# A change to a kernel

A Trainium2 kernel in raw Bass. Each change is traced through the code before it is run; then its result is given, and at the end why.

## The inputs

From the reference program:

~~~python
D_MODEL = 1024
BATCH = 1
SEQ = 1024
DEPTH = 1
DEC_BATCH = 8
DEC_SEQ = 1
PAST_LEN = 2048
PAGE_SIZE = 128
N_HEADS = 8
KV_HEADS = 2
HEADS_PER_GROUP = N_HEADS // KV_HEADS
HEAD_DIM = 64
Q_DIM = N_HEADS * HEAD_DIM
KV_DIM = KV_HEADS * HEAD_DIM
CMP_LEN = 32
CMP_STRIDE = 16
CMP_HID = 2 * HEAD_DIM
SEL_LEN = 64
N_SEL_BLOCKS = 16
WINDOW = 512
Q_BLOCK = 128
GM_GROUPS = 4
GM_CHUNK = 128
GM_DIM = D_MODEL // 2
GM_GROUP_DIM = GM_DIM // GM_GROUPS
D_FF = -(-8 * D_MODEL // (3 * 256)) * 256
PLE_DIM = 256
N_BUCKETS = 32
MAX_DISTANCE = 128
EPS = 1e-6
NEG_INF = -1e30
FORCE_SCORE = 1e6
IN_DIM = Q_DIM + 6 * KV_DIM + 3 * N_HEADS + 2 * GM_DIM + 2 * D_MODEL
kernel_name = 'nsa_gmlp_parallel_hybrid_step'
~~~

The reference program's inputs, by name, type and shape:

~~~text
x_prompt: float32 [1, 1024, 1024]
x_sample: float32 [8, 1, 1024]
cache_cmp_kv: float32 [1, 160, 128, 2, 2, 64]
cache_slc_kv: float32 [1, 160, 128, 2, 2, 64]
state_win_kv: float32 [1, 8, 512, 2, 2, 64]
page_table: int32 [8, 16]
p_prompt: float32 [1, 1, 1024, 256]
p_sample: float32 [1, 8, 1, 256]
rel_bias: float32 [32, 8]
ln_mix_pre: float32 [1, 1024]
w_in: float32 [1, 1024, 4376]
cmp_pe_k: float32 [1, 32, 64]
cmp_w1_k: float32 [1, 2048, 128]
cmp_w2_k: float32 [1, 128, 64]
cmp_pe_v: float32 [1, 32, 64]
cmp_w1_v: float32 [1, 2048, 128]
cmp_w2_v: float32 [1, 128, 64]
gm_ln_g: float32 [1, 512]
gm_ln_b: float32 [1, 512]
gm_ws: float32 [1, 4, 128, 128]
gm_bs: float32 [1, 4, 128]
w_branch_nsa: float32 [1, 512, 1024]
w_branch_gm: float32 [1, 512, 1024]
w_out: float32 [1, 1024, 1024]
ln_mix_post: float32 [1, 1024]
ln_ffn_pre: float32 [1, 1024]
w_ffn_gate: float32 [1, 1024, 2816]
w_ffn_up: float32 [1, 1024, 2816]
w_ffn_down: float32 [1, 2816, 1024]
ln_ffn_post: float32 [1, 1024]
w_ple: float32 [1, 256, 1024]
w_ple_gate: float32 [1, 1024, 1024]
ln_ple_post: float32 [1, 1024]
~~~

## The kernel

This version passes the check below. Parts that the changes do not touch are left out, as marked.

~~~python
import itertools
from contextlib import ExitStack
import concourse.bass as bass
from concourse import mybir
F32 = mybir.dt.float32
F32R = mybir.dt.float32r
I32 = mybir.dt.int32
ALU = mybir.AluOpType
ACT = mybir.ActivationFunctionType
AX = mybir.AxisListType.X
P = 128
D = 1024
# ... lines 13 to 47 left out
class Stage:
# ... lines 49 to 53 left out
    def sems(self, names):
        new = [self.k.nc.alloc_semaphore(f"{self.name}_{n}") for n in names.split()]
        self.mine += new
        return new
# ... lines 58 to 64 left out
def build(nc, g, out, scratch, kept):
    with ExitStack() as ctx:
# ... lines 67 to 96 left out
        k.ident = sb("ident", [P, P])
# ... lines 98 to 112 left out
        k.QZ = sb("QZ", [P, 2, 2, 2, P], F32R)
# ... lines 114 to 179 left out
def load_x(k):
    nc, g = k.nc, k.g
    with Stage(k, "load") as st:
# ... lines 183 to 185 left out
        x_in = st.sems(" ".join(f"x_in_{t}" for t in range(9)))
        gains_turned, gains_out, near_in, repeated, row_done, row_out, pid_done, eye_in, const_in, ones_set, transposed, copied_even, copied_odd, rel_in, rel_sub, pid_in, pid_mul, squared = st.sems(
# ... lines 188 to 202 left out
        def _(sp):
            sp.dma_start(k.ident[:], g["eye"]).then_inc(eye_in, 16)
# ... lines 205 to 216 left out
            sp.dma_start(k.scratch.rearrange("h n -> (h n)").rearrange("(a p x) -> p a x", p=P, x=384),
                         row.unsqueeze(1).to_broadcast([P, H, 384])).then_inc(k.rows_stored, 16)
# ... lines 219 to 221 left out
        def _(act):
            act.dma_start(k.relb[0:32, :], g["rel_bias"]).then_inc(rel_in, 16)
            act.dma_start(far, g["rel_bias"][31:32, :].to_broadcast([32, H])).then_inc(rel_in, 16)
# ... lines 225 to 238 left out
        def _(pe):
            pe.wait_ge(eye_in, 16)
            for t in range(9):
# ... lines 242 to 245 left out
                for c in range(DC):
                    last = nc.tensor.transpose(ps[:, t % 3, c * P:c * P + m], xtok[0:m, t, c * P:(c + 1) * P],
                                               k.ident[0:m, 0:m])
# ... lines 249 to 255 left out
                if t == 6:
                    pe.wait_ge(const_in, 80)
                    pe.wait_ge(pid_mul, 4)
                    nc.tensor.transpose(tb[:, 0, 16:56], rows, k.ident[0:40, 0:40]).then_inc(gains_turned, 1)
        @block.vector
        def _(dve):
# ... lines 262 to 265 left out
            nc.vector.tensor_copy(spread, k.ident[0:16, 0:16].unsqueeze(2).to_broadcast([16, 16, 8])).then_inc(pid_mul, 1)
# ... lines 267 to 270 left out
            nc.vector.tensor_scalar(RB.rearrange("p (r h) -> p r h", h=H), k.relb[:].unsqueeze(1).to_broadcast([33, 16, H]), -1.0, None,
# ... lines 272 to 275 left out
            for t in range(0, 9, 2):
                m = P if t < TT else B
                if t == 4:
                    dve.wait_ge(pid_mul, 3)
                    dve.wait_ge(pid_done, 1)
                    nc.vector.scalar_tensor_tensor(out=k.pid[:], in0=tb[:, 0, 0:B], scalar=8.0, in1=sixteenth_f.to_broadcast([P, B]),
# ... lines 282 to 297 left out
class SquareSum:
    def __init__(self, k, st):
        self.k = k
        self.go, self.squared, self.summed = st.sems("ssq_go ssq_squared ssq_summed")
# ... lines 302 to 314 left out
def norm_stage(k, name, src, residual=None, onto=None, spill=False, known=False):
    nc = k.nc
    with Stage(k, name) as st:
        ps = st.psum("ps", [P, NT, 512])
        squared, summed, mean, inverse, root, scaled, added_pool, added, spilled = st.sems(
# ... lines 320 to 386 left out
class NormSplit:
    def __init__(self, k, st, gain, rstd):
        self.k, self.gain, self.rstd = k, gain, rstd
        self.scaled, self.hi_done, self.lo_done = st.sems("h_scaled h_hi h_lo")
# ... lines 391 to 410 left out
class GainSplit:
    def __init__(self, k, st, gain, src):
        self.k, self.gain, self.src = k, gain, src
        self.hi_done, self.lo_done = st.sems("h_hi h_lo")
# ... lines 415 to 429 left out
def row_spread(k, flat, rs):
    for t in range(9):
        m = P if t < TT else B
        x = k.nc.tensor.transpose(flat[:, t * P:t * P + m], rs[0:m, t:t + 1].to_broadcast([m, P]), k.ident[0:m, 0:m])
    return x
class RowRoot:
    def __init__(self, k, st, name):
        self.k = k
        self.rs = k.tiny[:, 0:9]
        self.cleared, self.mean, self.inverse, self.rooted = st.sems(" ".join(f"{name}_{x}" for x in ("cleared", "mean", "inverse", "rooted")))
# ... lines 440 to 473 left out
def project(k):
    nc, g, out, w = k.nc, k.g, k.out, k.g["w_in"]
    NG = 4
    with Stage(k, "proj") as st:
        acc = st.psum("acc", [P, 2, NT, 512])
        tp = st.psum("tp", [P, 2, 512])
        mm_done, acc_free, acted, tr_done, tp_free, hi_done, split_done, split_half, inverse, rooted, spilled, samples_copied = st.sems(
            "mm_done acc_free acted tr_done tp_free hi_done split_done split_half inverse rooted spilled samples_copied")
        gm_in, w_turned, w_masked, stats, norm, v_ready, biased, gated, smp_t, smp, v_stored = st.sems(
# ... lines 483 to 518 left out
        def _(sp):
            sp.dma_start(k.kept, k.Z[:, 13104:21360]).then_inc(spilled, 16)
            for j, (kind, i) in enumerate(tiles):
# ... lines 522 to 531 left out
                if j == 6:
                    sp.wait_ge(spilled, 16)
                    sp.wait_ge(h.lo_done, DC)
                    sp.dma_start(gb, g["gm_ln_g"].to_broadcast([P, GM])).then_inc(gm_in, 16)
                    sp.dma_start(bb, g["gm_ln_b"].to_broadcast([P, GM])).then_inc(gm_in, 16)
                    sp.dma_start(wraw, g["gm_ws"].rearrange("(g t) s -> t g s", g=NG)).then_inc(gm_in, 16)
                    sp.dma_start(upper, g["upper"]).then_inc(gm_in, 16)
                    sp.dma_start(bs, g["gm_bs"].rearrange("g t -> (g t)").unsqueeze(0).to_broadcast([P, 512])
                                 .rearrange("p (g t) -> p g t", g=NG)).then_inc(gm_in, 16)
                    sp.dma_start(w00, g["gm_ws"].rearrange("(g t) s -> g t s", g=NG)[:, 0, 0].unsqueeze(0).to_broadcast([P, NG]),
# ... lines 542 to 586 left out
        def _(pe):
            def turn(x):
# ... lines 589 to 594 left out
                for q in range(3):
                    pe.wait_ge(tp_free, n + q - 1)
                    bank = (n + q) % 2
                    if q < 2:
                        for t in range(4):
                            last = nc.tensor.transpose(tp[:, bank, t * P:t * P + m], tmp[0:m, (4 * q + t) * P:(4 * q + t + 1) * P],
                                                       k.ident[0:m, 0:m])
                    else:
                        last = nc.tensor.transpose(tp[0:B, bank, 0:m], tmp[0:m, T:N], k.ident[0:m, 0:m])
                    last.then_inc(tr_done, 1)
            def spread():
                pe.wait_ge(rooted, 1)
                for q in range(3):
                    if q == 2:
                        pe.wait_ge(tp_free, 1)
                    if q < 2:
                        for t in range(4):
                            last = nc.tensor.transpose(tp[:, q, t * P:(t + 1) * P], rs[:, 4 * q + t:4 * q + t + 1].to_broadcast([P, P]),
                                                       k.ident[:])
                    else:
                        last = nc.tensor.transpose(tp[:, 0, 0:B], rs[0:B, TT:TT + 1].to_broadcast([B, P]), k.ident[0:B, 0:B])
                    last.then_inc(tr_done, 1)
            for u, x in enumerate(users):
                kind, i = x
                if kind == "gm":
# ... lines 620 to 628 left out
                    if i == 0:
                        for q in range(NG):
                            last = nc.tensor.transpose(tp[:, 1, q * B:(q + 1) * B], k.vtok[0:B, TT, q * P:(q + 1) * P],
                                                       k.ident[0:B, 0:B])
# ... lines 633 to 648 left out
                if x == ("u", 1):
                    pe.wait_ge(gm_in, 96)
                    pe.wait_ge(tp_free, 3 + 3 * len(turned))
                    for q in range(NG):
                        last = nc.tensor.transpose(tp[:, 0, q * P:(q + 1) * P], wraw[:, q, :], k.ident[:])
# ... lines 654 to 705 left out
        def _(dve):
# ... lines 707 to 724 left out
            def mixed(u):
                i = users[u][1]
                dve.wait_ge(mm_done, u + 1)
                nc.vector.tensor_tensor(mix[:, i % 2, :].rearrange("p (c t) -> p c t", c=TT),
                                        acc[:, u % 2].rearrange("p n w -> p (n w)")[:, 0:T].rearrange("p (c t) -> p c t", c=TT),
                                        bs[:, i, :].unsqueeze(1).to_broadcast([P, TT, P]), ALU.add).then_inc(acc_free, 1)
# ... lines 731 to 760 left out
            nc.vector.tensor_tensor(wT, tp[:, 0, :].rearrange("p (g t) -> p g t", g=NG),
                                    upper.unsqueeze(1).to_broadcast([P, NG, P]), ALU.mult).then_inc(w_masked, 1)
# ... lines 763 to 769 left out
            for a, b, m in ((0, TT, P), (TT, 9, B)):
                v = k.vtok[0:m, a:b, :]
                nc.vector.tensor_tensor(v, v, gb[0:m, :].unsqueeze(1).to_broadcast([m, b - a, GM]), ALU.mult).then_inc(stats, 1)
            dve.wait_ge(stats, 30)
            evacuate(at["u", 3])
            nc.vector.tensor_tensor(k.vtok[:, 0:TT, :], k.vtok[:, 0:TT, :], bb.unsqueeze(1).to_broadcast([P, TT, GM]),
# ... lines 776 to 808 left out
def compress(k):
    nc, g = k.nc, k.g
    with Stage(k, "cmp") as st:
# ... lines 812 to 814 left out
        w1_hi, w1_lo, tp_hi, regrouped_k, regrouped_v, w2_in, w2_cleared, pe_copied, tr_done, tp_copied, pre_done, silu_done, kv_done, kv_copied, vc_cleared = st.sems(
# ... lines 816 to 860 left out
        def _(pe):
            def turn(s, i):
                n = rows[s]
                for q in range(4 * i, 4 * i + 4):
# ... lines 865 to 869 left out
                    for j in range(4):
                        f = (j % 2) * 1024 + (2 * (q % 4) + j // 2) * P
                        last = nc.tensor.transpose(tp[:, q % 4, j * P:j * P + n], src[0:n, f:f + P], k.ident[0:n, 0:n])
# ... lines 873 to 995 left out
    out = [(k.sel[0:33, 0:128], oh[:, 0:128]),
           (k.sel[0:33, 128:256].rearrange("q (r p) -> q r p", r=16),
            oh[:, OH_SLC:OH_ALL].rearrange("q (r p) -> q r p", r=16)[:, :, 120:128]),
           (k.sel[0:33, 256:384].rearrange("q (r n) -> q r n", r=4),
            oh[:, OH_WIN:OH_SLC].rearrange("q (r n) -> q r n", r=4)[:, :, 96:128]),
           (k.sel[0:NCS, 384:417], g["overlap"]), (k.sel[0:64, 420:484], g["same_group"]),
           (k.sel[0:24, 484:492], g["head_of"]), (k.sel[0:24, 492:495], g["branch_of"])]
    return out
def gather_past(k, pool, b):
    pool.indirect_dma_start(out=k.past[b], out_offset=None, in_=k.g["cache_slc_kv"],
                            in_offset=bass.IndirectOffsetOnAxis(ap=k.pid[:, b:b + 1], axis=0)).then_inc(k.gathered[b], 16)
def sample_attention(k):
    nc, g = k.nc, k.g
    R = B * H
    with Stage(k, "smp") as st:
        tp = st.psum("tp", [P, 2, 512])
        sc = st.psum("sc", [P, 5, 512])
        misc = st.psum("misc", [P, 512])
        win_in = st.sems(" ".join(f"win_in_{j}" for j in range(4)))
        nb_in, cmp_set, bc_set, edge, keys_hi, keys_lo, keys_lo1, before_in, cleared, placed, qs_placed, q_ready, wide, gate_rows, gp_turned, group_out, scored_cmp, negated, exped_cmp, inverted_cmp, scaled, turned_cmp, turned_out, imp1, imp1_out, imp, imp_out, ranked, spread, mask_out, gates_done, gates_out, new_done, new_out = st.sems(
            "nb_in cmp_set bc_set edge keys_hi keys_lo keys_lo1 before_in cleared placed qs_placed q_ready wide gate_rows gp_turned group_out scored_cmp negated exped_cmp inverted_cmp scaled turned_cmp turned_out "
            "imp1 imp1_out imp imp_out ranked spread mask_out gates_done gates_out new_done new_out")
        win_done, turned, act_copied, dve_copied, self_done, scored, minimum, win_min, exped, selves, totals, pv_done, o_part, o_turned, o_done, zeroed = st.sems(
            "win_done turned act_copied dve_copied self_done scored minimum win_min exped selves totals pv_done o_part o_turned o_done zeroed")
        past = [x.rearrange("p (r f) -> p r f", r=16) for x in k.past]
        GW = k.CW[:].rearrange("p (j r f) -> p j r f", j=4, r=4)
        kT = [k.W[:].rearrange("p a c m -> p (a c m)").rearrange("p (j n) -> p j n", j=4),
              k.E[:, 2304:4352].rearrange("p (j n) -> p j n", j=4)]
        c = k.sel
        ohc, ohs, ohw = c[0:33, 0:128], c[0:33, 128:256].rearrange("q (r p) -> q r p", r=16), c[0:33, 256:384].rearrange(
            "q (r n) -> q r n", r=4)
        OV, G64, head_of, branch_of = c[0:NCS, 384:417], c[0:64, 420:484], c[0:24, 484:492], c[0:24, 492:495]
        e = k.E[:, 4352:5632]
        padded = e[:, 0:1152]
        QM = e[:, 0:256].rearrange("p (b x) -> p b x", b=B)
        LG = e[0:24, 256:512].rearrange("p (b x) -> p b x", b=B)
        SPREAD = e[0:64, 512:768].rearrange("p (b x) -> p b x", b=B)
        SAMPLE = e[0:B, 768:1024].rearrange("p (b x) -> p b x", b=B)
        RBP = e[0:33, 1024:1152].rearrange("p (j x) -> p j x", j=4)
        PCT = e[0:NCS, 1152:1216]
        on = [k.ONr[:, N * i:N * i + 1024] for i in range(4)]
        PA, PB, PW = on[0], on[1], on[2][:, 0:512]
        VR = on[2][:, 512:1024].rearrange("p (i v f) -> p i v f", i=2, v=2)
        PT = on[3][:, 0:640].rearrange("p (c j h) -> p c j h", c=20, j=4)
        GP4 = on[3][0:64, 640:896].rearrange("p (q m) -> p q m", q=4)
        MASK = on[3][:, 640:896].rearrange("p (i n) -> p i n", i=2)
        OH = on[3][:, 896:1024]
        at = [0]
        def room(words, rows=R):
            a = at[0]
            at[0] += words
            return on[0][0:rows, a:a + words]
        QS, relb64 = room(576, P), room(64, 33)
        S, IM, SC, cnt, MQ, MF, quarter, row, nmc, lc, lic, GP = (room(128)[:, 0:NCS], room(33), room(44), room(8), room(8), room(33),
                                                                  room(4), room(3), room(1), room(1), room(1), room(64))
        before = on[1][0:R, 592:856]
        LGR = on[1][0:24, 528:592]
        C1, C2 = (on[1][0:R, 264 * i:264 * i + 264].rearrange("p (j i) -> p j i", j=8) for i in range(2))
        nm, selfs, lay, total, F = (k.tiny[:, a:b] for a, b in ((0, 2), (2, 4), (4, 10), (10, 12), (12, 14)))
        gates = k.tiny2[:, 0:6].rearrange("p (i r) -> p i r", i=2)
        vnew = k.kvtok[0:B, TT, :].rearrange("p (r s f) -> p r s f", r=3, s=2)[:, 1:3, 1, :]
        units = [[(q, j) for pair in ((0,), (1,), (2,), (3,)) for j in pair for q in range(2)] + [(q, j) for q in range(2, 5) for j in range(4)]
                 for i in range(2)]
        units[0] = [(0, 0), (0, 1), (1, 0), (1, 1), (0, 2), (1, 2), (0, 3), (1, 3)] + units[0][8:]
        uses, copier, counts = [], {}, {"act": 0, "dve": 0}
        for i in range(2):
            for q, j in units[i]:
                uses.append(("keys", i, q, j))
            for x in (4, 0, 1, 2, 3):
                uses.append(("p", i, x, 0))
        for n, u in enumerate(uses):
            who = "act" if u[0] == "keys" and (n < 8 or u[3] % 2 == 0) else "dve"
# ... lines 1068 to 1073 stand in the diff
        block = st.block()
        @block.sync
        def _(sp):
            for q in range(4):
                a = (1 + 8 * q) * NSEL
                sp.dma_start(before[16 * q:16 * q + 16], g["before"][:, a:a + 8 * NSEL].to_broadcast([16, 8 * NSEL])).then_inc(before_in, 16)
            for b in range(B):
                if b == 4:
                    sp.wait_ge(pv_done, 1)
                sp.dma_start(GW[:, b % 4], g["state_win_kv"][b, :, :].rearrange("(n r) f -> n r f", r=4)).then_inc(win_in[b % 4], 16)
            sp.wait_ge(k.rows_stored, 16)
            sp.wait_ge(scored, 10)
            shifted = k.scratch.rearrange("h n -> (h n)")[127:127 + P * 3071].rearrange("(i w) -> i w", w=3071)
            for h in range(H):
                sp.dma_start(k.NB[:, h, :], shifted[:, 384 * h:384 * h + 256]).then_inc(nb_in, 16)
            for b in (6, 7):
                sp.wait_ge(k.gathered[b], 16)
            for c in range(4):
                sp.dma_start(k.Q[:, c, 0:T], k.q_spill[:, c, :]).then_inc(k.q_back, 16)
            for spill, x in zip(k.og_spill, (k.OG[:, :, 0:T], k.OG[:, :, T:N])):
                sp.dma_start(x, spill).then_inc(k.og_back, 16)
            sp.wait_ge(nb_in, 16 * H)
        @block.gpsimd
        def _(pool):
            gather_past(k, pool, 5)
            for b in (6, 7):
                pool.wait_ge(pv_done, 1)
                gather_past(k, pool, b)
            for b in range(B):
                pool.wait_ge(k.gathered[b], 16)
            pool.wait_ge(win_done, 2)
            pool.wait_ge(keys_hi, 1)
            nc.gpsimd.tensor_tensor(k.KL[g0_], k.KT[g0_, :, 0:T], k.KH[g0_, 0].bitcast(F32), ALU.subtract).then_inc(keys_lo, 1)
            pool.wait_ge(pv_done, 2)
            nc.gpsimd.memset(k.BC[:, :, 0:48], 0.0).then_inc(bc_set, 1)
            nc.gpsimd.memset(k.BC[:, :, 63:119], -NEG).then_inc(bc_set, 1)
            pool.wait_ge(nb_in, 16 * H)
            nc.gpsimd.tensor_copy(k.BC[:, :, 48:63], k.NB[:, :, 16:256].rearrange("p h (m x) -> p h m x", x=16)[:, :, :, 15]).then_inc(bc_set, 1)
            pool.wait_ge(bc_set, 3)
            pool.wait_ge(keys_lo, 1)
        def tp_bank(pe, u):
            n = uses.index(u)
            if n >= 2:
                wait_copied(pe, uses[n - 2])
            return tp[:, n % 2, :]
        @block.tensor
        def _(pe):
            def keys(i, q, j):
                if q == 0:
                    pe.wait_ge(k.gathered[4 * i + j], 16)
# ... lines 1124 to 1129 stand in the diff
                last.then_inc(turned, 1)
            def scores(i, q):
                for j in range(4):
                    wait_copied(pe, ("keys", i, q, j))
                if i:
                    pe.wait_ge(exped, 3)
                for j in range(4):
                    nc.tensor.matmul(sc[32 * j:32 * j + 32, q, :], QM[:, 4 * i + j, :], kT[q % 2][:, j, :], start=True, stop=False)
                if q < 4:
                    near = sc[:, q, :].rearrange("p (r n) -> p r n", r=4)[:, :, 120:128]
                    last = nc.tensor.matmul(near, RBP, ohs[:, 4 * q:4 * q + 4, :], start=False, stop=True)
                else:
                    near = sc[:, q, :].rearrange("p (r n) -> p r n", r=4)[:, :, 96:128]
                    last = nc.tensor.matmul(near, RBP, ohw, start=False, stop=True)
                last.then_inc(scored, 1)
            def self_scores(i):
                pe.wait_ge(zeroed, 1)
                if i:
                    pe.wait_ge(o_done, 2)
                for kv in range(2):
                    for j in range(4):
                        b = 4 * i + j
                        nc.tensor.matmul(misc[32 * j:32 * j + 32, 384 + kv:385 + kv], QM[:, b, :], k.KT[:, kv, T + b:T + b + 1],
                                         start=True, stop=False)
                    last = nc.tensor.matmul(misc[:, 384 + kv:385 + kv], RBP, ohc[:, NCS:P], start=False, stop=True)
                last.then_inc(self_done, 1)
            def compressed_values(i):
                for j in range(4):
                    b = 4 * i + j
                    nc.tensor.matmul(misc[32 * j:32 * j + H, 256:384], PCT[:, b * H:(b + 1) * H], k.VC[0:NCS, b, :], start=True, stop=True)
# ... lines 1160 to 1165 stand in the diff
                last.then_inc(turned, 1)
            def values(i, x):
                wait_copied(pe, ("p", i, x, 0))
                for y in range(4):
                    for j in range(4):
                        rhs = past[4 * i + j][:, 4 * x + y, P:2 * P] if x < 4 else GW[:, j, y, P:2 * P]
                        a = 0 if x < 4 else P
                        last = nc.tensor.matmul(misc[32 * j:32 * j + H, a:a + P], PT[:, 4 * x + y, j, :], rhs,
                                                start=(x in (0, 4) and y == 0), stop=(x in (3, 4) and y == 3))
                if x == 4:
                    last.then_inc(win_done, 1)
                if x == 3:
                    last.then_inc(pv_done, 1)
            def finish(i):
                compressed_values(i)
                turn_p(i, 4)
                for x in (4, 0, 1, 2, 3):
                    if x != 3:
                        turn_p(i, (x + 1) % 5)
# ... lines 1185 to 1190 stand in the diff
                nc.tensor.matmul(sc[0:R, 2, 0:NCS], QS[:, b * R:(b + 1) * R], k.KC[:, b, 0:NCS], start=(b == 0), stop=False)
            nc.tensor.matmul(sc[0:R, 2, 0:NCS], relb64, ohc[:, 0:NCS], start=False, stop=True).then_inc(scored_cmp, 1)
            pe.wait_ge(wide, 7)
            pe.wait_ge(gate_rows, 2)
            pe.wait_ge(q_ready, 2)
            nc.tensor.matmul(sc[0:R, 3, 0:3], LGR, branch_of, start=True, stop=True)
            for i in range(2):
                last = nc.tensor.matmul(sc[:, 3, 8 + 3 * i:11 + 3 * i], LG[:, 4 * i:4 * i + 4, :], branch_of, start=True, stop=True)
            last.then_inc(gates_done, 1)
            for i in range(2):
                for v in range(2):
                    a = 256 * i + P * v
                    last = nc.tensor.matmul(sc[:, 4, a:a + P], SAMPLE[:, 4 * i:4 * i + 4, :], vnew[:, v, :], start=True, stop=True)
            last.then_inc(new_done, 1)
            nc.tensor.transpose(sc[0:R, 1, 0:R], GP, k.ident[0:R, 0:R]).then_inc(gp_turned, 1)
            keys(0, 0, 0)
            keys(0, 0, 1)
            pe.wait_ge(scaled, 1)
            nc.tensor.transpose(sc[0:NCS, 0, 0:R], S, k.ident[0:R, 0:R]).then_inc(turned_cmp, 1)
            keys(0, 1, 0)
            pe.wait_ge(turned_out, 1)
            pe.wait_ge(gates_out, 2)
            nc.tensor.matmul(sc[0:R, 3, 64:64 + NSEL], PCT, OV, start=True, stop=True).then_inc(imp1, 1)
            pe.wait_ge(imp1_out, 3)
            nc.tensor.matmul(sc[0:R, 2, 0:NSEL], GP, IM, start=True, stop=True)
            for q in range(4):
                last = nc.tensor.matmul(sc[0:R, 2, 36:44], GP4[:, q, :], IM[:, 1 + 8 * q:9 + 8 * q], start=(q == 0), stop=(q == 3))
            last.then_inc(imp, 1)
            keys(0, 1, 1)
            keys(0, 0, 2)
            keys(0, 1, 2)
            self_scores(0)
            pe.wait_ge(ranked, 6)
            pe.wait_ge(group_out, 1)
            for i in range(2):
                last = nc.tensor.matmul(sc[:, 3, P + 32 * i:P + 32 * i + 32], SPREAD[:, 4 * i:4 * i + 4, :], MF[:, 0:32],
                                        start=True, stop=True)
            last.then_inc(spread, 1)
            keys(0, 0, 3)
            keys(0, 1, 3)
            pe.wait_ge(imp_out, 1)
            pe.wait_ge(mask_out, 1)
            pe.wait_ge(new_out, 1)
            for i in range(2):
                if i:
                    for q, j in units[i][0:8]:
                        keys(i, q, j)
                    self_scores(i)
                for q in range(5):
                    scores(i, q)
                    if q < 3:
                        for j in range(4):
                            keys(i, q + 2, j)
                finish(i)
        def copy_keys(eng, copy, done, i, q, j):
            u = ("keys", i, q, j)
            eng.wait_ge(turned, uses.index(u) + 1)
            if 5 * i + q >= 2:
                eng.wait_ge(scored, 5 * i + q - 1)
            if i and q < 2:
                eng.wait_ge(scored, 5)
            copy(kT[q % 2][:, j, :], tp[:, uses.index(u) % 2, :]).then_inc(done, 1)
        @block.scalar
        def _(act):
            def copy(dst, src):
                return nc.scalar.activation(dst, src, ACT.Copy)
            def keys_here(i, some):
                for q, j in some:
                    if copier[("keys", i, q, j)][0] == "act":
                        copy_keys(act, copy, act_copied, i, q, j)
            act.wait_ge(cleared, 2)
            for i in range(2):
                own = slice(i * HD, (i + 1) * HD)
                nc.scalar.activation(QM[own, :, 4 * i:4 * i + 4], k.QS8[own].rearrange("p c b -> p b c"), ACT.Copy,
                                     scale=-1.0).then_inc(q_ready, 1)
            nc.scalar.activation(SAMPLE[:, :, 0:H], k.ident[0:B, 0:B].unsqueeze(2).to_broadcast([B, B, H]), ACT.Copy).then_inc(wide, 1)
            nc.scalar.activation(RBP[:, :, 0:H], k.relb[:].unsqueeze(1).to_broadcast([33, 4, H]), ACT.Copy, scale=-1.0).then_inc(wide, 1)
            act.wait_ge(k.sel_in, 7 * 16)
            own = G64.rearrange("p (m x) -> p m x", x=4)[:, :, 0]
            nc.scalar.activation(GP.rearrange("p (q m) -> p q m", q=4), own.unsqueeze(1).to_broadcast([R, 4, 16]), ACT.Copy).then_inc(wide, 1)
            for q in range(4):
                nc.scalar.activation(GP4[:, q, 16 * q:16 * q + 16], own, ACT.Copy).then_inc(wide, 1)
            act.wait_ge(negated, 1)
            nc.scalar.activation(S, sc[0:R, 2, 0:NCS], ACT.Exp, bias=nmc, accum_out=lc).then_inc(exped_cmp, 1)
            act.wait_ge(new_done, 1)
            nc.scalar.activation(VR, sc[:, 4, :].rearrange("p (i v f) -> p i v f", i=2, v=2), ACT.Copy).then_inc(new_out, 1)
            for i in range(2):
                keys_here(i, units[i])
                act.wait_ge(minimum, 5 * i + 5)
                if i:
                    act.wait_ge(totals, 1)
                    act.wait_ge(o_part, 2)
                    act.wait_ge(turned, 25)
                act.wait_ge(win_min, 2 * i + 2)
                nc.scalar.activation(PW, sc[:, 4, :], ACT.Exp, bias=nm[:, 1:2], scale=-1.0, accum_out=lay[:, 3:4]).then_inc(exped, 1)
                nc.scalar.activation(PA, sc[:, 0:2, :].rearrange("p q n -> p (q n)"), ACT.Exp, bias=nm[:, 0:1], scale=-1.0,
                                     accum_out=lay[:, 0:1]).then_inc(exped, 1)
                nc.scalar.activation(PB, sc[:, 2:4, :].rearrange("p q n -> p (q n)"), ACT.Exp, bias=nm[:, 0:1], scale=-1.0,
                                     accum_out=lay[:, 1:2]).then_inc(exped, 1)
                for r in range(2):
                    nc.scalar.activation(lay[:, 2 + 3 * r:3 + 3 * r], selfs[:, r:r + 1], ACT.Exp, bias=nm[:, r:r + 1],
                                         scale=-1.0).then_inc(selves, 1)
            act.wait_ge(scored, 10)
            for to in (g0_, g1_):
                nc.scalar.activation(k.KH[to, 0], k.KT[g0_, :, 0:T], ACT.Copy).then_inc(keys_hi, 1)
            act.wait_ge(win_done, 2)
            for to in (g1_, g0_):
                nc.scalar.activation(k.KH[to, 1], k.KT[g1_, :, 0:T], ACT.Copy).then_inc(keys_hi, 1)
# ... lines 1299 to 1304 stand in the diff
            for i in range(2):
                own = slice(i * HD, (i + 1) * HD)
                nc.vector.tensor_copy(QS[own].rearrange("p (b x) -> p b x", b=B)[:, :, 4 * i:4 * i + 4],
                                      k.QS8[own].rearrange("p c b -> p b c")).then_inc(qs_placed, 1)
            nc.vector.memset(padded, 0.0).then_inc(cleared, 1)
            nc.vector.memset(GP4, 0.0).then_inc(cleared, 1)
            dve.wait_ge(k.sel_in, 7 * 16)
            dve.wait_ge(cleared, 2)
            heads = k.gfm[:].unsqueeze(2).to_broadcast([24, B, H]), head_of.unsqueeze(1).to_broadcast([24, B, H])
            nc.vector.tensor_tensor(LG[:, :, 0:H], heads[0], heads[1], ALU.mult).then_inc(gate_rows, 1)
            nc.vector.tensor_tensor(LGR.rearrange("p (b h) -> p b h", b=B), heads[0], heads[1], ALU.mult).then_inc(gate_rows, 1)
            for x in (IM[:, 0:1], IM[:, 31:33]):
                nc.vector.memset(x, FORCE / 4).then_inc(imp1_out, 1)
            nc.vector.memset(MF[:, 0:1], 0.0).then_inc(zeroed, 1)
            nc.vector.memset(misc[:, 0:384], 0.0).then_inc(zeroed, 1)
            nc.vector.memset(lay[:, 4:5], 0.0).then_inc(zeroed, 1)
            nc.vector.tensor_reduce(quarter, k.ident[0:R, 0:R].rearrange("p (q m) -> p q m", q=4), AX, ALU.add).then_inc(placed, 1)
            dve.wait_ge(scored_cmp, 1)
            nc.vector.tensor_reduce(nmc, sc[0:R, 2, 0:NCS], AX, ALU.max, negate=True).then_inc(negated, 1)
            dve.wait_ge(gates_done, 1)
            nc.vector.tensor_copy(gates, sc[:, 3, 8:14].rearrange("p (i r) -> p i r", i=2)).then_inc(gates_out, 1)
            nc.vector.tensor_copy(row, sc[0:R, 3, 0:3]).then_inc(gates_out, 1)
            dve.wait_ge(gp_turned, 1)
            dve.wait_ge(cleared, 2)
            nc.vector.tensor_copy(SPREAD[:, :, 0:H], sc[0:R, 1, 0:R].rearrange("p (b h) -> p b h", b=B)).then_inc(group_out, 1)
            dve.wait_ge(exped_cmp, 1)
            nc.vector.reciprocal(lic, lc).then_inc(inverted_cmp, 1)
            dve.wait_ge(inverted_cmp, 1)
            nc.vector.tensor_scalar(S, S, lic, None, ALU.mult).then_inc(scaled, 1)
            dve.wait_ge(turned_cmp, 1)
            nc.vector.tensor_copy(PCT, sc[0:NCS, 0, 0:R]).then_inc(turned_out, 1)
            dve.wait_ge(imp1, 1)
            nc.vector.tensor_copy(IM[:, 1:31], sc[0:R, 3, 65:95]).then_inc(imp1_out, 1)
            dve.wait_ge(imp, 1)
            nc.vector.tensor_copy(SC, sc[0:R, 2, 0:44]).then_inc(imp_out, 1)
            dve.wait_ge(imp_out, 1)
            one = SC[:, 0:NSEL].unsqueeze(1).to_broadcast([R, 8, NSEL])
            other = SC[:, 36:44].unsqueeze(2).to_broadcast([R, 8, NSEL])
            nc.vector.tensor_tensor(C1, one, other, ALU.is_gt).then_inc(ranked, 1)
            nc.vector.tensor_tensor(C2, one, other, ALU.is_equal).then_inc(ranked, 1)
            dve.wait_ge(ranked, 2)
            dve.wait_ge(before_in, 64)
            nc.vector.tensor_tensor(C2, C2, before.rearrange("p (j i) -> p j i", j=8), ALU.mult).then_inc(ranked, 1)
            dve.wait_ge(ranked, 3)
            nc.vector.tensor_tensor(C1, C1, C2, ALU.add).then_inc(ranked, 1)
            dve.wait_ge(ranked, 4)
            nc.vector.tensor_reduce(cnt, C1, AX, ALU.add).then_inc(placed, 1)
            dve.wait_ge(placed, 2)
            nc.vector.tensor_scalar(MQ, cnt, float(TOPK) - 0.5, -NEG, ALU.is_ge, ALU.mult).then_inc(ranked, 1)
            dve.wait_ge(ranked, 5)
            dve.wait_ge(zeroed, 3)
            nc.vector.tensor_tensor(MF[:, 1:33].rearrange("p (q j) -> p q j", q=4), MQ.unsqueeze(1).to_broadcast([R, 4, 8]),
                                    quarter.unsqueeze(2).to_broadcast([R, 4, 8]), ALU.mult).then_inc(ranked, 1)
            dve.wait_ge(spread, 1)
            nc.vector.tensor_copy(MASK.rearrange("p i (j y) -> p (i j) y", y=4),
                                  sc[:, 3, P:P + 64].unsqueeze(2).to_broadcast([P, 64, 4])).then_inc(mask_out, 1)
            dve.wait_ge(mask_out, 1)
            def keys_here(i, some):
                for q, j in some:
                    if copier[("keys", i, q, j)][0] == "dve":
                        copy_keys(dve, nc.vector.tensor_copy, dve_copied, i, q, j)
            def attention_constants():
                nc.vector.memset(k.KCS[:, :, NCP:HD].bitcast(F32), 0.0).then_inc(cmp_set, 1)
                for to in (g0_, g1_):
                    nc.vector.tensor_copy(k.KCS[to, 0, 0:NCP], k.KC[g0_, 8, 0:NCP]).then_inc(cmp_set, 1)
                    nc.vector.tensor_copy(k.KCS[to, 1, 0:NCP], k.KC[g1_, 8, 0:NCP]).then_inc(cmp_set, 1)
                dve.wait_ge(cmp_set, 5)
                for x, own in enumerate((g0_, g1_)):
                    nc.vector.tensor_tensor(k.KCS[own, 2, 0:NCP], k.KC[own, 8, 0:NCP], k.KCS[own, x, 0:NCP].bitcast(F32),
                                            ALU.subtract).then_inc(cmp_set, 1)
                dve.wait_ge(k.att_in, 32)
                first = k.gtok[:, 0, :].rearrange("p (h r) -> p h r", r=3)[:, :, 0]
                nc.vector.tensor_scalar(first, first, k.tiny2[:, 6:7], None, ALU.mult).then_inc(edge, 1)
                nc.vector.tensor_scalar(k.WM[:], k.WM[:], -1.0, None, ALU.mult).then_inc(edge, 1)
            def selected_minimum(i, q):
                dve.wait_ge(scored, 5 * i + q + 1)
                dve.wait_ge(minimum, 5 * i + q + 1)
                x = sc[:, q, :].rearrange("p (r n) -> p r n", r=4)
                mask = MASK[:, i, :].unsqueeze(1).to_broadcast([P, 4, P])
                nc.vector.tensor_tensor_reduce(out=x, in0=x, in1=mask, scale=1.0, scalar=nm[:, 0:1] if q else selfs[:, 0:1],
                                               op0=ALU.add, op1=ALU.min, accum_out=nm[:, 0:1]).then_inc(minimum, 1)
            for i in range(2):
                keys_here(i, units[i][0:8])
                dve.wait_ge(self_done, i + 1)
                if i:
                    dve.wait_ge(selves, 2)
                nc.vector.tensor_copy(selfs, misc[:, 384:386]).then_inc(minimum, 1)
                for q in range(5):
                    if q < 3:
                        keys_here(i, units[i][8 + 4 * q:12 + 4 * q])
                    if q < 4:
                        selected_minimum(i, q)
                dve.wait_ge(scored, 5 * i + 5)
                nc.vector.tensor_reduce(nm[:, 1:2], sc[:, 4, :], AX, ALU.min).then_inc(win_min, 1)
                dve.wait_ge(win_min, 2 * i + 1)
                nc.vector.tensor_tensor(nm[:, 1:2], nm[:, 1:2], selfs[:, 1:2], ALU.min).then_inc(win_min, 1)
                for x in (4, 0, 1, 2, 3):
                    u = ("p", i, x, 0)
                    dve.wait_ge(turned, uses.index(u) + 1)
                    nc.vector.tensor_copy(PT[:, 4 * x:4 * x + 4], tp[:, uses.index(u) % 2, :]
                                          .rearrange("p (c j h) -> p c j h", c=4, j=4)[:, :, :, 0:H]).then_inc(dve_copied, 1)
                dve.wait_ge(exped, 3 * i + 3)
                dve.wait_ge(selves, 2 * i + 2)
                nc.vector.tensor_reduce(total, lay.rearrange("p (r x) -> p r x", r=2), AX, ALU.add).then_inc(totals, 1)
                dve.wait_ge(totals, 3 * i + 1)
                nc.vector.reciprocal(F, total).then_inc(totals, 1)
                dve.wait_ge(totals, 3 * i + 2)
                nc.vector.tensor_tensor(F, F, gates[:, i, 1:3], ALU.mult).then_inc(totals, 1)
                dve.wait_ge(totals, 3 * i + 3)
                if i:
                    dve.wait_ge(keys_hi, 3)
                    nc.vector.tensor_tensor(k.KL[g1_], k.KT[g1_, :, 0:T], k.KH[g1_, 1].bitcast(F32), ALU.subtract).then_inc(keys_lo1, 1)
                dve.wait_ge(new_out, 1)
                dve.wait_ge(pv_done, i + 1)
                a, b_ = VR[:, i, 0, :], VR[:, i, 1, :]
                nc.vector.scalar_tensor_tensor(out=a, in0=a, scalar=lay[:, 2:3], in1=misc[:, 0:P], op0=ALU.mult, op1=ALU.add).then_inc(o_part, 1)
                nc.vector.scalar_tensor_tensor(out=b_, in0=b_, scalar=lay[:, 5:6], in1=misc[:, P:2 * P], op0=ALU.mult, op1=ALU.add).then_inc(o_part, 1)
                nc.vector.tensor_scalar(OH, misc[:, 2 * P:3 * P], gates[:, i, 0:1], None, ALU.mult).then_inc(o_part, 1)
                dve.wait_ge(o_part, 5 * i + 3)
                nc.vector.scalar_tensor_tensor(out=OH, in0=a, scalar=F[:, 0:1], in1=OH, op0=ALU.mult, op1=ALU.add).then_inc(o_part, 1)
                dve.wait_ge(o_part, 5 * i + 4)
                nc.vector.scalar_tensor_tensor(out=OH, in0=b_, scalar=F[:, 1:2], in1=OH, op0=ALU.mult, op1=ALU.add).then_inc(o_part, 1)
                dve.wait_ge(o_turned, i + 1)
                for gr in range(2):
                    h0 = slice(gr * HD, (gr + 1) * HD)
                    nc.vector.tensor_copy(k.ON[h0, :, T + 4 * i:T + 4 * i + 4],
                                          misc[h0, 0:P].rearrange("p (j x) -> p x j", j=4)[:, 4 * gr:4 * gr + 4, :]).then_inc(o_done, 1)
                if i == 0:
                    attention_constants()
            dve.wait_ge(keys_lo1, 1)
            dve.wait_ge(cmp_set, 7)
            dve.wait_ge(edge, 2)
            dve.wait_ge(o_done, 4)
            dve.wait_ge(gates_out, 2)
            dve.wait_ge(group_out, 1)
def prompt_attention(k):
    nc = k.nc
    S = 8 * TT
    with Stage(k, "att") as st:
        sS = st.psum("slc", [P, 1024])
        sW = st.psum("win", [P, 1024])
        tp = st.psum("tp", [P, 3, 512])
        op = st.psum("op", [P, 512])
        q_hi, q_ready, scored_s, scored_w, biased, neg_s, neg_w, exp_s, exp_w, factor_s, factor_w, p_ready, pt_done, act_copied, dve_copied, pv_done, o_copied, cleared, x_back = st.sems(
            "q_hi q_ready scored_s scored_w biased neg_s neg_w exp_s exp_w factor_s factor_w p_ready pt_done act_copied dve_copied pv_done o_copied cleared x_back")
        xr = k.X[:].rearrange("p c t -> p (c t)")
        PR = [k.Hr[:, 0:1792], k.Hr[:, 1792:3584], xr[:, 5920:7712]]
        flat = [xr[:, 4128:5920], k.Hr[:, 3584:5376], k.Hr[:, 5376:7168]]
        QT = k.QT
        small = k.tiny
        nm = [small[:, 0:3], small[:, 3:6]]
        l = [small[:, 6:9], small[:, 9:12], small[:, 12:15]]
        li = [k.tiny2[:, 0:3], k.tiny2[:, 3:6]]
        lo = [k.tiny2[:, 6:7], k.tiny2[:, 7:8]]
        plan, ng, g0, copier = [], [], [], []
        counts = {"act": 0, "dve": 0}
# ... lines 1461 to 1485 left out
        def evacuate(s, q):
            m = min(4, len(blocks(s)) - 4 * q)
            bank = (g0[s] + q) % 3
            return turned_group(s, q, m), tp[:, bank, 0:m * P].rearrange("p (j n) -> p j n", n=P)
# ... lines 1490 to 1503 left out
        def _(pe):
            def queries(s):
                _, c, gr, _ = plan[s]
                return k.QT[:, (s // 4) % 2, (s // 2) % 2, gr, :], k.QZ[:, (s // 4) % 2, (s // 2) % 2, gr, :]
# ... lines 1508 to 1537 left out
            def turns(s):
                t, c, gr, wb = plan[s]
                cols = blocks(s)
                for q in range(ng[s]):
# ... lines 1542 to 1547 left out
                    for j, a in enumerate(cols[4 * q:4 * q + 4]):
                        last = nc.tensor.transpose(tp[:, g % 3, j * P:(j + 1) * P], PR[s % 3][:, a:a + P], k.ident[:])
# ... lines 1550 to 1631 left out
        def _(dve):
            def queries(i):
# ... lines 1634 to 1640 left out
                for gr in range(2):
# ... lines 1642 to 1646 left out
                    nc.vector.tensor_copy(k.QZ[own, i % 2, :, gr, :], QT[own, i % 2, :, gr, :].bitcast(F32)).then_inc(q_ready, 1)
# ... lines 1648 to 1713 left out
            nc.vector.memset(k.QZ[:].bitcast(F32), 0.0).then_inc(cleared, 1)
# ... lines 1715 to 1730 left out
def merge(k):
    nc, g, w = k.nc, k.g, k.g["w_in"]
    with Stage(k, "merge") as st:
        acc = st.psum("acc", [P, 2, NT, 512])
        gates_done, branch_done, scaled, sig, gated, merged, hi_done, split_half, split_done, bw_hi, bw_done, b_hi, b_lo = st.sems(
# ... lines 1736 to 1861 left out
def out_projection(k):
    nc, g = k.nc, k.g
    with Stage(k, "out") as st:
        acc = st.psum("acc", [P, 2, NT, 512])
        mm_done, acc_free, hi_done, split_done, m_hi, m_lo, x_back = st.sems(
# ... lines 1867 to 1925 left out
def ffn(k):
    nc, g = k.nc, k.g
    with Stage(k, "ffn") as st:
        acc = st.psum("acc", [P, 8, 512])
        gate_done, up_done, silu_done, gated, scaled, rescaled, spread, mixed, x_new, squared2, summed2, r_copied, spilled, zeroed = st.sems(
            "gate_done up_done silu_done gated scaled rescaled spread mixed x_new squared2 summed2 r_copied spilled zeroed")
        h_hi, h_lo, c_hi, c_split, eaten, scaled_x, t_sum, t_hi, b_hi, built, stored, x_back = st.sems(
            "h_hi h_lo c_hi c_split eaten scaled_x t_sum t_hi b_hi built stored x_back")
        w_hi, w_lo, w_sum, product, copied, taken, d_hi, d_split, half_done, acc_free, a_hi, a_lo, slot_ok = st.sems(
            "w_hi w_lo w_sum product copied taken d_hi d_split half_done acc_free a_hi a_lo slot_ok")
        w_in = st.sems("w_in_11 w_in_12 w_in_21 w_in_22")
        d_in = st.sems("d_in_0 d_in_1")
        raw_in = st.sems("raw_first raw_rest raw_staged raw_17 raw_18 raw_19 raw_20 raw_21")
# ... lines 1939 to 2111 left out
        def _(pe):
# ... lines 2113 to 2167 left out
            nc.tensor.matmul(mean[1], k.ident[:], zeros, start=True, stop=False)
# ... lines 2169 to 2186 left out
            nc.tensor.matmul(mean[1], k.ident[:], zeros, start=False, stop=True).then_inc(roots[1].mean, 1)
# ... lines 2188 to 2190 left out
            for t in range(9):
                m = P if t < TT else B
                to = flat2[:, t * P:t * P + m] if t < TT else flat2s
                last = nc.tensor.transpose(to, roots[1].rs[0:m, t:t + 1].to_broadcast([m, P]), k.ident[0:m, 0:m])
# ... lines 2195 to 2518 left out
def ple(k):
    nc, g = k.nc, k.g
    with Stage(k, "ple") as st:
# ... lines 2522 to 2524 left out
        p_in, e_in, tr_done, tr_copied, gate_done, e_done, e_copied, sig, gated, hi_done, split_done, spread, r_copied, mixed, x_new, x_hi, x_lo, scaled = st.sems(
# ... lines 2526 to 2531 left out
        zeroed, squared7, gained, x_turned, x_copied, y_turned, summed, stores = st.sems(
# ... lines 2533 to 2563 left out
        def _(pe):
            row_sums(k, acc[:, 0, 0, 0:9], k.ssq).then_inc(root.mean, 1)
            pe.wait_ge(p_in, 32)
            for n in range(2):
                for t in range(4):
                    last = nc.tensor.transpose(tp[:, n, t * P:(t + 1) * P], ptok[:, 4 * n + t, 0:P], k.ident[:])
# ... lines 2570 to 2572 left out
            for n in range(2, 6):
                q = n % 3
                pe.wait_ge(tr_copied, n - 1)
                if q < 2:
                    for t in range(4):
                        last = nc.tensor.transpose(tp[:, n % 2, t * P:(t + 1) * P], ptok[:, 4 * q + t, P:2 * P], k.ident[:])
                else:
                    c = n // 3
                    last = nc.tensor.transpose(tp[:, n % 2, 0:B], ptok[0:B, TT, c * P:(c + 1) * P], k.ident[0:B, 0:B])
# ... lines 2582 to 2608 left out
            def turn(to, src, t, done):
                m = P if t < TT else B
                for c in range(DC):
                    last = nc.tensor.transpose(to[0:m, c * P:(c + 1) * P], src[:, c, t * P:t * P + m], k.ident[:])
# ... lines 2613 to 2615 left out
            nc.tensor.matmul(mean, k.ident[:], zeros, start=True, stop=False)
# ... lines 2617 to 2625 left out
            nc.tensor.matmul(mean, k.ident[:], zeros, start=False, stop=True).then_inc(end.mean, 1)
# ... lines 2627 to 2806 left out
~~~

## The check

Each version is built for the chip and then run in the instruction-level simulator with its race detector on. The run must end, and the outputs must be finite and agree with the reference within bounds. A version can fail by a data race, a semaphore race, a deadlock, NaN or inf, wrong values, a read of memory that it has not written, or a refusal by the build. The simulator fills memory that was never written with NaN and refuses most reads of bytes that still belong to an earlier tile.

## Change 1, to the kernel above

~~~diff
--- before.py
+++ after.py
@@ -1068,6 +1068,8 @@
             counts[who] += 1
             copier[u] = (who, counts[who])
         copied = {"act": act_copied, "dve": dve_copied}
+        (dense_in,) = st.sems("dense_in")
+        dense = k.QZ[:].rearrange("p a b c m -> p (a b c m)")
         def wait_copied(eng, u):
             eng.wait_ge(copied[copier[u][0]], copier[u][1])
         g0_, g1_ = slice(0, HD), slice(HD, P)
@@ -1124,6 +1126,7 @@
                 if q == 4:
                     pe.wait_ge(win_in[j], 16 * i + 16)
                 bank = tp_bank(pe, ("keys", i, q, j))
+                nc.tensor.matmul(bank, dense[:, 0:P], dense[:, 512:1024], start=True, stop=True)
                 for x in range(4):
                     src = past[4 * i + j][:, 4 * q + x, 0:P] if q < 4 else GW[:, j, x, 0:P]
                     last = nc.tensor.transpose(bank[:, x * P:(x + 1) * P], src, k.ident[:])
@@ -1160,6 +1163,7 @@
             def turn_p(i, x):
                 pe.wait_ge(exped, 3 * i + (2, 2, 3, 3, 1)[x])
                 bank = tp_bank(pe, ("p", i, x, 0))
+                nc.tensor.matmul(bank, dense[:, 0:P], dense[:, 512:1024], start=True, stop=True)
                 src = (PA, PA, PB, PB, PW)[x][:, (0, 512, 0, 512, 0)[x]:]
                 for y in range(4):
                     last = nc.tensor.transpose(bank[:, y * P:(y + 1) * P], src[:, y * P:(y + 1) * P], k.ident[:])
@@ -1185,6 +1189,7 @@
                     values(i, x)
                 pe.wait_ge(o_part, 5 * i + 5)
                 nc.tensor.transpose(misc[:, 0:P], OH, k.ident[:]).then_inc(o_turned, 1)
+            pe.wait_ge(dense_in, 1)
             pe.wait_ge(k.sel_in, 7 * 16)
             pe.wait_ge(qs_placed, 4)
             for b in range(B):
@@ -1299,6 +1304,7 @@
             act.wait_ge(keys_hi, 4)
         @block.vector
         def _(dve):
+            nc.vector.tensor_copy(dense.rearrange("p (r m) -> p r m", r=8), k.ident[:].unsqueeze(1).to_broadcast([P, 8, P])).then_inc(dense_in, 1)
             nc.vector.memset(QS, 0.0).then_inc(qs_placed, 1)
             nc.vector.tensor_copy(relb64.rearrange("p (b h) -> p b h", b=B), k.relb[:].unsqueeze(1).to_broadcast([33, B, H])).then_inc(qs_placed, 1)
             dve.wait_ge(qs_placed, 2)
~~~

### Trace

1. The hunks, in order.
 - Setup: new semaphore `dense_in`; `dense` is a flat [128, 1024] view of `k.QZ` (F32R).
 - `keys`: a matmul into `tp` bank `n % 2`, all 512 columns, before the four transposes.
 - `turn_p`: the same matmul before its four transposes.
 - PE start: `pe.wait_ge(dense_in, 1)`.
 - DVE start: a `tensor_copy` of the identity, repeated 8 times, into `dense`, raising `dense_in` by 1.

2. Shapes and names. `k.QZ = sb("QZ", [P, 2, 2, 2, P], F32R)` holds 2·2·2·128 = 1024 words per partition, so "p (a b c m)" is contiguous and 512:1024 is in bounds. The copy writes [128, 8, 128] from `k.ident[:].unsqueeze(1).to_broadcast([P, 8, P])`, the same shape. No SBUF is allocated. `(dense_in,) = st.sems("dense_in")` unpacks a one-element list. The stage had 4 + 34 + 16 = 54 semaphores and now has 55. The Trainium skill's overview gives 256 per core; the stage-independent ones are in left-out lines, so the full total cannot be formed, but `sems` records each stage's own in `self.mine`.

3. Is the matmul legal? Both operands are F32R in SBUF and written as F32R by a VectorE copy, so any demand for rounded producers is met. K = 128, M = 128, N = 512; the output is fp32, 512 × 4 = 2048 bytes, exactly one bank of `tp` [P, 2, 512]. The Trainium skill's PSUM page sets one bank as the limit. The values 0 and 1 are exact. Legal.

4. Are the bytes of `dense` written before the first read? The DVE copy is its stream's first instruction in this stage. PE waits `dense_in` ≥ 1 ahead of `k.sel_in`, and so ahead of `keys(0, 0, 0)`. The source `k.ident` was loaded in the load stage under `eye_in`, and its VectorE reads there and PE transposes in later stages already consume it. The copy waits for nothing in this stage, so the new PE wait cannot form a cycle.

5. Does something else live in QZ during this stage? The printed uses are `queries(s)` in `prompt_attention`, the copies into `k.QZ[own, ...]`, and the memset to 0 there. The sample stage's names use, among others, `k.E`, `k.W`, `k.CW`, `k.ONr`, `k.tiny` and `k.sel`; the sync queue refills `k.Q` and `k.OG`, different names. Nothing printed reads QZ between.
 Attention needs zeros in the halves it does not copy. Its own `nc.vector.memset(k.QZ[:].bitcast(F32), 0.0)` belongs to that later stage, so the identities do not survive into it.

6. Can that memset overtake PE reads of `dense`? The last dummy matmul is in `turn_p(1, 3)`. After it PE issues values, then the OH transpose with `.then_inc(o_turned, 1)`. The TensorE page says matmuls start and complete in program order, so `o_turned` = 2 covers every dummy. DVE executes `dve.wait_ge(o_turned, i + 1)` with i = 1 before leaving the stage. The same chain orders the copy before the memset.

7. Could the dummy overwrite a bank still being read? `tp_bank` runs first. At n = 0 and 1 there is no wait: banks 0 and 1 are new to this stage, and the transposes already wrote there at that point. At n = 2, ("keys",0,1,0), the wait is on the copy of use 0. A middle use, n = 20, is ("p",0,4,0): the first 20 uses are keys, it takes bank 0, and the wait is on use 18. The last, n = 49, waits on use 47. The matmul follows each wait, so ScalarE or VectorE has finished with the bank. The copies await `turned`, raised by the last transpose after the dummy; no reader is in the bank beside it.

8. Do dummy values leak into the transposes? The dummy leaves identities and has_written set on all 512 columns. If a transpose accumulated, 1s would be added. In the kernel as it stood, use n + 2 transposes into the bank where use n left bits set, with no VectorE clear, and the result passes; transposes therefore overwrite. Four of them cover columns 0:512 and all 128 partitions, so no dummy column is left. Both writers are TensorE with full 128-row tiles, so the different-row-tile collision does not apply, and order is program order.

9. Is an open accumulation disturbed? `start=True` clears bits in the dummy's own bank only. Groups in `misc` (columns 0:256, `values`) and `sc` are in other banks: 2 + 5 + 1 fill all eight. The `turn_p` calls inside `finish`, issued before and between the `values` calls, touch only `tp`.

10. Do counts move? The dummies carry no `then_inc`; `turned`, `uses.index(u) + 1` and the literal `act.wait_ge(turned, 25)` stay valid. `dense_in` has one increment and one waiter.

11. Forecast: no fault found. The riskiest access is the full-bank matmul into `tp`, closed by `tp_bank`'s `wait_copied(pe, uses[n - 2])` and by overwriting transposes. What remains is left-out use of QZ. The dummy computes nothing used, yet the real results stay intact, which suits work that keeps the PE clock up rather than a stub.

Verdict before the run: it passes the check (chance of passing: 90 in 100).

### Result

The version passed the check. It also gave the right result on a Trainium2 chip.

## Why change 1 passed

A near version deadlocked:

~~~text
DeadlockException: Deadlock detected!
simulate(): machine quiescent with 19 timeline(s) still parked — deadlock:
  core 0 I-4387: parked on SemWait { wait: SyncWait { sync_type: semaphore, id: 173, ant_name: Some("smp_pv_done"), wait_mode: sem_ge_imm, wait_value: Some(1), wait_reg: None }, receive_overhead_ns: 0 }
  core 0 I-4417: parked on SemWait { wait: SyncWait { sync_type: semaphore, id: 173, ant_name: Some("smp_pv_done"), wait_mode: sem_ge_imm, wait_value: Some(1), wait_reg: None }, receive_overhead_ns: 8 }
[cut]
~~~

From that version to this one:

~~~diff
--- before.py
+++ after.py
@@ -1305,4 +1305,5 @@
         @block.vector
         def _(dve):
+            nc.vector.tensor_copy(dense.rearrange("p (r m) -> p r m", r=8), k.ident[:].unsqueeze(1).to_broadcast([P, 8, P])).then_inc(dense_in, 1)
             nc.vector.memset(QS, 0.0).then_inc(qs_placed, 1)
             nc.vector.tensor_copy(relb64.rearrange("p (b h) -> p b h", b=B), k.relb[:].unsqueeze(1).to_broadcast([33, B, H])).then_inc(qs_placed, 1)
@@ -1389,5 +1390,4 @@
                 nc.vector.tensor_tensor_reduce(out=x, in0=x, in1=mask, scale=1.0, scalar=nm[:, 0:1] if q else selfs[:, 0:1],
                                                op0=ALU.add, op1=ALU.min, accum_out=nm[:, 0:1]).then_inc(minimum, 1)
-            nc.vector.tensor_copy(dense.rearrange("p (r m) -> p r m", r=8), k.ident[:].unsqueeze(1).to_broadcast([P, 8, P])).then_inc(dense_in, 1)
             for i in range(2):
                 keys_here(i, units[i][0:8])
~~~

The copy into `dense` could most easily have broken the schedule by its place in the DVE stream. PE's first line in the stage is `pe.wait_ge(dense_in, 1)`, so none of its work here, `scored_cmp` included, starts until the copy completes. In this version the copy is DVE's first instruction of the stage and waits for nothing in it.

The near version put the same copy just before `for i in range(2):`, after DVE's `dve.wait_ge(scored_cmp, 1)`. PE raises `scored_cmp` only after passing `dense_in`, and DVE raises `dense_in` only after passing `scored_cmp`: a cycle. The message shows two waits for `smp_pv_done` to reach 1. They are likely `sp.wait_ge(pv_done, 1)` and `pool.wait_ge(pv_done, 1)`, starved because PE never reaches `values`. The printed part does not show the DVE and PE pair. The rule comes from the code's wait order.

The dummy's data is harmless. `tp_bank` waits for the copy of use n - 2 before the matmul, four transposes then cover all 512 columns, and `turned` rises only on the last. The later memset of `k.QZ` follows `dve.wait_ge(o_turned, i + 1)`.

The trace in hindsight. The forecast was right. Step 4 decided it: it placed the copy first on DVE, found that it "waits for nothing in this stage", and concluded that the PE wait cannot form a cycle, which is what the near version breaks. Recounted: 4 + 34 + 16 = 54 semaphores, 55 after the change; use 20 is ("p", 0, 4, 0) in bank 0, and use 49 waits on use 47. Step 2's semaphore total and step 5's use of `k.QZ` were left open by left-out lines; the run settles both for this build. Step 8 inferred that transposes overwrite from the earlier kernel's pass; the simulator and the chip result agree. The purpose given in step 11, keeping the PE clock up, is a guess.

To carry over. When a change puts a new wait at the head of one engine's stream, check that the instruction raising it stands before every wait, on its own engine, for work that the blocked engine has yet to issue.
